# A change to a kernel

A Trainium2 kernel in raw Bass. Each change is traced through the code before it is run; then its result is given, and at the end why.

## The inputs

From the reference program:

~~~python
D_MODEL = 1024
BATCH = 1
SEQ = 256
DEPTH = 2
HEAD_DIM = 64
N_HEAD_SLOTS = D_MODEL // HEAD_DIM
MIX_WIDTH = N_HEAD_SLOTS * HEAD_DIM
HEADS_PER_MIXER = N_HEAD_SLOTS // 2
KV_HEADS = 2
GROUP = HEADS_PER_MIXER // KV_HEADS
HQ = HEADS_PER_MIXER * HEAD_DIM
KVW = KV_HEADS * HEAD_DIM
Q_BLOCK = 128
NSA_CMP_LEN = 32
NSA_CMP_STRIDE = 16
NSA_SEL_LEN = 64
NSA_SEL_TOP = 8
NSA_WINDOW = 512
NSA_FORCE = 1e4
SWA_WINDOW = 128
MOBA_BLOCK = 256
MOBA_TOP = 3
MOBA_Q_CHUNK = 32
REL_BUCKETS = 32
REL_MAX_DIST = 128
D_FF = ((8 * D_MODEL // 3 + 255) // 256) * 256
RMS_EPS = 1e-6
NEG = -1e30
AB_WIDTH = HQ + 6 * KVW + 3 * HEADS_PER_MIXER + HQ + 2 * KVW
CD_WIDTH = HQ + 2 * KVW + 3 * HQ
N_EVEN = (DEPTH + 1) // 2
N_ODD = DEPTH // 2
DEPTH_2 = 1
MIX_WIDTH_2 = D_MODEL
ATTN_WIDTH = MIX_WIDTH_2 // 2
N_Q_HEADS = ATTN_WIDTH // HEAD_DIM
N_KV_HEADS = 2
KV_WIDTH = N_KV_HEADS * HEAD_DIM
TOK_WIDTH = MIX_WIDTH_2 - ATTN_WIDTH
N_TOK_HEADS = TOK_WIDTH // HEAD_DIM
CHUNK = 128
def setup_inputs(seed=0):
    out = dict(first_inputs(seed))
    for name, value in second_inputs(seed + 1).items():
        if name != "x":
            out[name + "_2"] = value
    return out
def setup_inputs(seed=0):
    import zlib
    import numpy as np
    out = dict(_drawn_inputs(seed))
    spreads = {}
    factors = {'swa_sinks': 8.0,
     'b_ada_2': 5.744,
     'g_norm1_2': 5.083,
     'g_q_2': 8.0,
     'g_k_2': 8.0,
     'g_tok_v_2': 8.0,
     'b_s_2': 8.0,
     'g_attn_out_2': 7.397,
     'g_tok_out_2': 7.247,
     'g_norm2_2': 5.274,
     'b_conv_2': 8.0}
    for name, (base, spread) in spreads.items():
        noise = np.random.default_rng([zlib.crc32(name.encode()), seed]).standard_normal(out[name].shape)
        drawn = base * np.exp(spread * noise) if base else spread * noise
        out[name] = __import__('jax').numpy.asarray(drawn.astype(out[name].dtype))
    for name, factor in factors.items():
        out[name] = (out[name] * factor).astype(out[name].dtype)
    return out
~~~

## The kernel

This version passes the check below. Parts that the changes do not touch are left out, as marked.

~~~python
import math
from contextlib import ExitStack
import numpy as np
import concourse.bass as bass
from concourse import mybir
F32 = mybir.dt.float32
F32R = mybir.dt.float32r
ALU = mybir.AluOpType
ACT = mybir.ActivationFunctionType
AX = mybir.AxisListType.X
P = 128
D = 1024
KT = D // P
S = 256
# ... lines 15 to 33 left out
for _name, _n in (("ab", AB_UNITS), ("f0", FFN_UNITS), ("cd", CD_UNITS), ("f1", FFN_UNITS),
# ... lines 35 to 127 left out
def build_program(nc, A):
    with ExitStack() as ctx:
        def sb(name, shape, dt=F32):
# ... lines 131 to 182 left out
        bank = [ctx.enter_context(nc.psum_tensor(f"bank{i}", [P, 512], F32)) for i in range(8)]
# ... lines 184 to 219 left out
        misc_psum = sem("misc_psum")
        misc_taken = sem("misc_taken")
# ... lines 222 to 227 left out
        sc_ready = sem("sc_ready")
# ... lines 229 to 291 left out
        qk_ln = sem("qk_ln")
        tables_ready = sem("tables_ready")
        tok_mixed = sem("tok_mixed")
        qk_rot = sem("qk_rot")
        qk_done = sem("qk_done")
        tokv_ms = sem("tokv_ms")
        tokv_rstd = sem("tokv_rstd")
        tokv_ready = sem("tokv_ready")
        tok_psum = sem("tok_psum")
        tok_ready = sem("tok_ready")
        tokms = sem("tokms")
        tokrstd = sem("tokrstd")
        an_in = sem("an_in")
        an_out = sem("an_out")
        mixf_ready = sem("mixf_ready")
        mixH_ready = sem("mixH_ready")
        out_ready = sem("out_ready")
        out_stored = sem("out_stored")
# ... lines 310 to 323 stand in the diff
        SCALED0 = {"cd": 0, "sb": 18}
        NUNITS = {"cd": CD_UNITS, "sb": SB_UNITS}
        AB_PROJ = [0, 1, 2, 6, 7, 8, 9, 10, 11, 12, 13, 14, 15]
        AB_TILE = [0, 1, 2, 3, 5, 6, 7, 8, 4, 9, 10, 11, 12]
        AB_NUMBER = {e: n for n, e in enumerate(AB_PROJ)}
        AB_STEPS = 15
        AB_FILL = [[8], [9], [10], [], [11], [12], [13], [14], [15], [16], [17], [18], [19, 20], [21, 22], [23]]
        def ab_split(s):
            return min(29, max(e for fill in AB_FILL[:s + 1] for e in fill) + 5)
        def ab_jobs(s):
            return min(JOBS_END["ab"], JOBS_END["start"] + (24 * (s + 1) + 13) // 14)
        def ab_heads(s):
            t, tiles = (s // 2, ((5, 2, 0), (5, 3, 1))[s % 2]) if s < 8 else (s - 8, (9, 4, 2))
            return t, tiles[0] + t, tiles[1], tiles[2]
        def ab_head(b):
            s = b // 2
            return ab_heads(s)[0] + 4 * (b % 2)
        AB_FT_STEP = [5, 6, 7, 9, 10, 11, 12, 13]
        Y_BANK = {"ab": 2}
# ... lines 343 to 376 left out
        def gu_banks(phase, t):
            return (bank[0] if phase == "f0" and t == 0 else bank[4 + t % 2]), bank[7 - t % 2]
# ... lines 379 to 382 left out
        def proj_bank(phase, e):
            if phase == "ab":
# ... lines 385 to 398 left out
        TILE0 = {"f0": 0, "f1": FT, "f2": 2 * FT}
# ... lines 400 to 402 left out
        JOBS = [START_JOBS[q] + (acc0, START_JOBS[q][2]) for q in ON_VECTOR]
        JOBS_END = {"start": len(JOBS)}
        JOBS += [(1, k, n * D, acc0, n * D) for k in range(KT) for n in range(2)]
        JOBS_END["modA1"] = len(JOBS)
        JOBS += [(0, k, 2 * D, acc0, 2 * D) for k in range(KT)]
        JOBS_END["ab"] = len(JOBS)
        late_acc = strips[:, 6:8, :, :].rearrange("p a s j -> p (a s j)")
        def ffn_jobs(m):
            return ([(m + d, k, n * D, *((acc1, (n + 1) * D) if d == 1 else (acc0, n * D)))
                     for k in range(KT) for d in (1, 2) for n in range(2)]
                    + [(m, k, 2 * D, acc1, 0) for k in range(KT)])
        JOBS += ffn_jobs(1)
        JOBS_END["f0"] = len(JOBS)
        JOBS += [(2, k, 2 * D, acc0, 2 * D) for k in range(KT)]
        JOBS_END["cd"] = len(JOBS)
        JOBS += [(5, k, 2 * D, late_acc, 0) for k in range(KT)]
        JOBS_END["late"] = len(JOBS)
        JOBS += ffn_jobs(3)
        JOBS_END["f1"] = len(JOBS)
        JOBS += [(4, k, 2 * D, acc0, 2 * D) for k in range(KT)]
# ... lines 423 to 429 stand in the diff
        TAIL_JOBS = {16: 2, 17: 2, 18: 1, 19: 1, 20: 1, 21: 1}
        def jobs_of(phase, t):
            if phase == "f2":
                return 0
            return 2 if t < 16 else TAIL_JOBS[t]
        def mod_column(m, j):
            if j >= 16:
                a, at = (acc1, 0) if m in (1, 3) else ((late_acc, 0) if m == 5 else (acc0, 2 * D))
                j -= 16
            else:
                a, at = (acc1, D) if m in (2, 4) else (acc0, 0)
            return a[:, at + j * P:at + (j + 1) * P]
        strips_flat = strips[:, :, :, :].rearrange("p a s j -> p (a s j)")
        spare_job = strips[:, 4:6, :, :].rearrange("p a s j -> p (a s j)")
        third = [acc1[:, n * D:(n + 1) * D] for n in range(3)]
        start_slots = [raw[:, 4, :], raw[:, 5, :], otok[:, 0, :], sn[:, :, :].rearrange("p a b -> p (a b)"),
                       pr[:, :, :].rearrange("p a b -> p (a b)"), otok[:, 1, :], modbuf[:, 0, :], modbuf[:, 1, :],
# ... lines 447 to 450 left out
        def job_value(d):
            if d < JOBS_END["ab"]:
                return 16 * ((d - JOBS_END["start"]) // 2 + 1)
            return 16 * ((d - JOBS_END["ab"]) // 4 + 1)
        def job_buffer(d):
            if d < JOBS_END["start"]:
                q = ON_VECTOR[d]
                return start_slots[q], start_full[q], 16
            if d < JOBS_END["ab"]:
                return modbuf[:, d % 2, :], mod_full[d % 2], job_value(d)
            n = (d - JOBS_END["ab"]) % 4
# ... lines 462 to 469 left out
        FIDX = {"ab": 0, "f0": 1, "f1": 2, "f2": 3}
        def wait_y(eng, phase, b):
# ... lines 472 to 475 left out
            else:
                wait_unit(eng, 23 if phase == "ab" else BASE[phase] + 3 * FT - 1)
# ... lines 478 to 496 left out
        def _(sp):
# ... lines 498 to 510 left out
            def load_job(d):
                m, k, col, _, _ = JOBS[d]
                if d >= JOBS_END["ab"] + 4:
                    sp.wait_ge(mod_used, d - 3)
                elif JOBS_END["start"] + 2 <= d < JOBS_END["ab"] + 2:
# ... lines 516 to 523 left out
            class Cursor:
                job = JOBS_END["start"]
            def jobs_upto(n):
                while Cursor.job < n:
                    load_job(Cursor.job)
                    Cursor.job += 1
# ... lines 530 to 556 left out
            jobs_upto(JOBS_END["start"] + 2)
            for p in range(12, 14):
                load_unit(p)
            for s in range(AB_STEPS):
                if s == 1:
                    sp.wait_ge(misc_psum, misc["cmpk"] + 1)
# ... lines 563 to 568 left out
                jobs_upto(ab_jobs(s))
            def ffn(phase, m):
                base = BASE[phase]
                d0 = JOBS_END["sb"] if phase == "f2" else JOBS_END[phase] - 5 * KT
                def step(t, i=None):
# ... lines 574 to 576 left out
                    if i is None:
                        if u < FT:
                            jobs_upto(Cursor.job + jobs_of(phase, u))
# ... lines 580 to 589 left out
                jobs_upto(Cursor.job + jobs_of(phase, 0))
# ... lines 591 to 599 left out
            ffn("f0", 1)
            for e in range(2, CD_UNITS):
                load_unit(BASE["cd"] + e + RING)
                jobs_upto(cd_jobs(e))
            ffn("f1", 3)
            for e in range(2, SB_UNITS):
                load_unit(BASE["sb"] + e + RING)
                jobs_upto(JOBS_END["f1"] + min(KT, 2 * e // 3))
# ... lines 608 to 615 left out
        def _(pool):
# ... lines 617 to 619 left out
            pool.wait_ge(misc_taken, misc["mod0h"] + 1)
# ... lines 621 to 625 left out
        def _(act):
# ... lines 627 to 644 left out
            def split_upto(n):
                while hi.at < min(n, N_UNITS):
                    split_high(hi.at)
                    hi.at += 1
# ... lines 649 to 656 left out
                    ready(b)
                    if n == 0 and b >= 2:
                        act.wait_ge(sq_used, b - 1)
                    nc.scalar.activation(squares_buffer(n, b), src(b), ACT.Square).then_inc(sq_ready, 1)
            def norm_a(a):
                n = NORMS.index(f"A{a}")
                squares(n, lambda b: act.wait_ge(x_landed, 16) if a == 0 else act.wait_ge(x_ready, KT * (a - 1) + 2 * b + 2),
                        lambda b: xfl[:, b * 512:(b + 1) * 512])
                norm_rstd(n)
                if a == 0:
                    split_upto(2)
                    for k in range(KT):
                        act.wait_ge(hf_ready, k + 1)
                        if k == 0:
                            act.wait_ge(misc_taken, misc["mod0h"] + 1)
                        nc.scalar.activation(hH[:, k, 0:S], tt[:, k, :], ACT.Identity,
                                             bias=mv[:, 0, k:k + 1]).then_inc(hH_ready, 1)
            def shift_high(a):
# ... lines 675 to 681 stand in the diff
            def raw_square(a, b):
                nc.scalar.activation(squares_buffer(1, b), xfl[:, b * 512:(b + 1) * 512],
# ... lines 684 to 693 stand in the diff
                norm_rstd(n)
            def norm_b(i, phase):
                n = NORMS.index(f"B{i}")
                squares(n, lambda b: wait_y(act, phase, b), lambda b: bank[Y_BANK.get(phase, 0) + b][:, :])
                norm_rstd(n)
            def take_proj(phase, e, dst, scale=1.0, func=ACT.Copy):
                wait_unit(act, BASE[phase] + e)
                nc.scalar.activation(dst, proj_bank(phase, e)[:, 0:S], func, scale=scale).then_inc(proj_done, 1)
            def unit_column(phase, e, scale=1.0):
                wait_unit(act, BASE[phase] + e)
                nc.scalar.activation(ucol[:, e % 2:e % 2 + 1], proj_bank(phase, e)[:, S:S + 1], ACT.Copy,
                                     scale=scale).then_inc(ucol_ready, 1)
                split_upto(BASE[phase] + min(e + 6, NUNITS[phase] + 5 if phase == "cd" else 16))
                act.wait_ge(ucol_ready, SCALED0[phase] + e + 1)
                act.wait_ge(unit_scaled, SCALED0[phase] + e + 1)
            def finish_unit(phase, e, dst, func=ACT.Identity):
                nc.scalar.activation(dst, dst, func, bias=ucol[:, e % 2:e % 2 + 1]).then_inc(proj_done, 1)
            def exp_rows(a, buf, src_banks=None):
# ... lines 712 to 788 left out
            act.wait_ge(misc_psum, misc["table"] + 1)
            for n in range(2):
                nc.scalar.activation(pt[:, n, :], bank[n][:, :], ACT.Copy).then_inc(misc_taken if n else table_half, 1)
            act.wait_ge(table_half, 1)
            act.wait_ge(misc_taken, misc["table"] + 1)
# ... lines 794 to 796 left out
            split_upto(3)
# ... lines 798 to 827 left out
            def ab_take(e):
                n = AB_NUMBER[e]
                take_proj("ab", e, proj[:, AB_TILE[n], :], -0.125 if AB_TILE[n] >= 5 else 1.0)
            split_upto(6)
            for e in range(3):
# ... lines 833 to 837 left out
                split_upto(7 + e)
# ... lines 839 to 845 left out
            split_upto(11)
            ab_take(6)
            act.wait_ge(misc_psum, misc["gatesT"] + 1)
            nc.scalar.activation(small[:, 0:48], bank[7][:, 0:48], ACT.Exp, scale=-1.0).then_inc(misc_taken, 1)
            split_upto(12)
            ab_take(7)
            for s in range(AB_STEPS):
# ... lines 853 to 863 left out
                split_upto(ab_split(s))
# ... lines 865 to 877 left out
            split_upto(29)
            norm_b(0, "ab")
            raw_a(1, BASE["f0"])
            ffn("f0", 1)
# ... lines 882 to 903 left out
            split_upto(end + 5)
            norm_b(2, "cd")
            raw_a(3, BASE["f1"])
            ffn("f1", 3)
# ... lines 908 to 915 left out
                nc.scalar.activation(tt[:, n % 2, :], unit_tile("sb", e), ACT.Square,
                                     bias=ucol[:, e % 2:e % 2 + 1]).then_inc(qk_sq, 1)
                finish_unit("sb", e, unit_tile("sb", e))
# ... lines 919 to 927 left out
            def exp_pair(t):
                for j in range(2):
                    a = 32 + 2 * t + j
                    act.wait_ge(neg_ready, a + 1)
                    if t >= 1:
                        act.wait_ge(pt_psum, a - 1)
                    for q in range(QT):
                        last = nc.scalar.activation(pr[:, j, q * S:(q + 1) * S], bank[j][:, q * S:(q + 1) * S], ACT.Exp,
                                                    bias=nm[:, 32 + t + 4 * j, q:q + 1],
                                                    scale=qrs[:, t, 2 * q + j:2 * q + j + 1],
                                                    accum_out=sm[:, 32 + t + 4 * j, q:q + 1])
                    last.then_inc(prob_ready, 1)
            def copy_second(t):
                a = 32 + 2 * t + 1
                act.wait_ge(pt_psum, a + 1)
                if t >= 1:
                    act.wait_ge(pv_done, a - 1)
                nc.scalar.activation(pt[:, 1, :], bank[3][:, :], ACT.Copy).then_inc(pt_ready, 1)
# ... lines 946 to 954 left out
                finish_unit("sb", e, unit_tile("sb", e), ACT.Gelu_apprx_tanh)
# ... lines 956 to 963 left out
            finish_unit("sb", 10, unit_tile("sb", 10))
            qk_rs(1)
            qk_unit(2)
            tok_square(0)
            tok_square(1)
            exp_pair(0)
            qk_unit(3)
            tok_square(2)
            tok_square(3)
            qk_rs(2)
            copy_second(0)
            exp_pair(1)
            act.wait_ge(tokms, 1)
            link(nc.scalar.activation(lnms[:, :], bank[7][:, 0:S], ACT.Ln, bias=epst[:, 0:1], scale=1.0 / 512))
            nc.scalar.activation(lnms[:, :], lnms[:, :], ACT.Exp, scale=-0.5).then_inc(tokrstd, 1)
            qk_unit(4)
            mix_high(0)
            mix_high(1)
# ... lines 982 to 993 stand in the diff
                                          accum_out=small[:, 48 + q:49 + q]))
            link(nc.scalar.activation(small[:, 50:52], small[:, 48:50], ACT.Ln, bias=epst[:, 0:1], scale=1.0 / 512))
            nc.scalar.activation(small[:, 52:54], small[:, 50:52], ACT.Exp, scale=-0.5).then_inc(an_in, 1)
            split_upto(base + 23)
            mix_high(2)
# ... lines 999 to 1004 stand in the diff
                raw_high(5, 2 * b + 1)
                raw_square(5, b)
                split_upto(base + 25 + b)
            act.wait_ge(x_ready, 4 * KT + 6)
            raw_square(5, 2)
            split_upto(end + 5)
            wait_unit(act, end - 1)
            for k in range(4, KT):
                raw_high(5, k)
            raw_square(5, 3)
            split_upto(end + RING)
            norm_rstd(NORMS.index("A5"))
            ffn("f2", None)
            norm_a(6)
        @block.vector
        def _(dve):
            chain = Count(dve_done)
# ... lines 1022 to 1035 left out
            def split_upto(n):
                while lo.at < min(n, N_UNITS):
                    split_low(lo.at)
                    lo.at += 1
            def jobs_upto(n):
                while lo.job < n:
                    do_job(dve, V, lo.job)
                    lo.job += 1
            def take(name):
                dve.wait_ge(misc_psum, misc[name] + 1)
            def taken(ins):
                ins.then_inc(misc_taken, 1)
            def mod_vector(m, name, lo_, up):
# ... lines 1049 to 1053 left out
                dve.wait_ge(misc_taken, misc[name] + 1)
# ... lines 1055 to 1063 left out
            def mod_take(name):
                take(name)
                parts = MOD_COLUMNS[name]
                for m, lo_, up in parts:
                    last = V.tensor_tensor(mv[:, m, lo_:up], mod_bank(name)[:, lo_:up], modb[:, m, lo_:up], ALU.add)
                taken(last)
                dve.wait_ge(misc_taken, misc[name] + 1)
                for m, lo_, up in parts:
                    if lo_ <= KT < up:
                        w = normw[:, 2 * m if m < 4 else 8 + (m - 4), :]
                        V.scalar_tensor_tensor(out=sc1[:, m, :], in0=mv[:, m, KT:2 * KT], scalar=1.0, in1=w,
                                               op0=ALU.add, op1=ALU.mult).then_inc(sc_ready, 1)
                    elif up == 24 and m < 4:
                        link(V.tensor_tensor(gw1[:, m, :], mv[:, m, 2 * KT:24], normw[:, 2 * m + 1, :], ALU.mult))
                    elif up == 24:
                        link(V.tensor_copy(gw1[:, m, :], mv[:, m, 2 * KT:24]))
            def shift_low(a):
                dve.wait_ge(sc_ready, a)
# ... lines 1082 to 1092 left out
                for k in range(KT):
                    ins = V.scalar_tensor_tensor(out=tt[:, k, :], in0=x[:, k, :], scalar=scale[:, k:k + 1],
                                                 in1=rstd[:, :], op0=ALU.mult, op1=ALU.mult)
                    if k % 2 == 1:
                        ins.then_inc(out_ready, 1)
            def add_pair(n, b):
                buf = squares_buffer(n, b)
                dve.wait_ge(sq_ready, 4 * n + b + 1)
                V.tensor_tensor(buf[:, 0:S], buf[:, 0:S], buf[:, S:2 * S], ALU.add).then_inc(pair_ready, 1)
            def norm_b(i, m, a, late, base):
                n = NORMS.index(f"B{i}")
                for b in range(4):
                    add_pair(n, b)
                dve.wait_ge(rstd_ready, n + 1)
                done = []
                def scaled(b):
                    chain.inc(V.tensor_tensor(tt[:, 2 * b:2 * b + 2, :],
                                              bank[(2 if i == 0 else 0) + b][:, :].rearrange("p (k s) -> p k s", k=2),
# ... lines 1111 to 1124 stand in the diff
                    raw_low(a, 2 * b)
                    raw_low(a, 2 * b + 1)
                split_upto(base + RING)
            def residual(phase, m, b):
                wait_y(dve, phase, b)
                for k in range(2 * b, 2 * b + 2):
                    V.scalar_tensor_tensor(out=x[:, k, :], in0=bank[b][:, (k % 2) * S:(k % 2 + 1) * S],
                                           scalar=gw1[:, m, k:k + 1], in1=x[:, k, :],
                                           op0=ALU.mult, op1=ALU.add).then_inc(x_ready, 1)
            def take_unit(phase, e, scale=1.0):
                dve.wait_ge(ucol_ready, SCALED0[phase] + e + 1)
                if e == 0:
                    dve.wait_ge(rstd_ready, NORMS.index("A2" if phase == "cd" else "A4") + 1)
                n = VALUES[phase].get(e)
                if n is not None and n not in (0, 1, 5, 6):
                    dve.wait_ge(v_turned, n - 1)
                dst, src = unit_tile(phase, e), proj_bank(phase, e)[:, 0:S]
                if scale == 1.0:
                    ins = V.tensor_tensor(dst, src, rstd[:, :], ALU.mult)
                else:
                    ins = V.scalar_tensor_tensor(out=dst, in0=src, scalar=scale, in1=rstd[:, :], op0=ALU.mult, op1=ALU.mult)
                ins.then_inc(unit_scaled, 1)
            def values(n):
# ... lines 1148 to 1184 left out
            def ffn(phase, m):
                base = BASE[phase]
                g0 = TILE0[phase]
                d0 = JOBS_END["sb"] if phase == "f2" else JOBS_END[phase] - 5 * KT
                def job(n, t, i):
                    if i is None:
                        if n < jobs_of(phase, t):
                            jobs_upto(lo.job + 1)
# ... lines 1193 to 1259 left out
                if phase == "f1":
# ... lines 1261 to 1278 left out
            jobs_upto(8)
            mod_vector(0, "mod0s", 8, 16)
            jobs_upto(9)
            dve.wait_ge(rstd_ready, 1)
            def scaled(b):
                for k in range(2 * b, 2 * b + 2):
                    last = V.scalar_tensor_tensor(out=tt[:, k, :], in0=x[:, k, :], scalar=sc1[:, 0, k:k + 1],
                                                  in1=rstd[:, :], op0=ALU.mult, op1=ALU.mult)
                    last.then_inc(hf_ready, 1)
            scaled(0)
            scaled(1)
            jobs_upto(10)
            scaled(2)
            scaled(3)
            split_upto(1)
            jobs_upto(JOBS_END["start"])
            split_upto(2)
# ... lines 1296 to 1301 left out
            split_upto(6)
# ... lines 1303 to 1349 left out
            split_upto(7)
# ... lines 1351 to 1353 left out
            split_upto(9)
            take("gates")
            taken(V.tensor_copy(gates_f, bank[7][0:24, 0:S]))
            split_upto(11)
            dve.wait_ge(misc_taken, misc["gatesT"] + 1)
            link(V.tensor_scalar(small[:, 0:48], small[:, 0:48], 1.0, None, ALU.add))
            link(V.reciprocal(gt[:, :, :].rearrange("p q n -> p (q n)"), small[:, 0:48]))
            split_upto(12)
            dve.wait_ge(strips_landed, 16 * (P // COPIES))
            for s in range(AB_STEPS):
# ... lines 1364 to 1380 left out
                split_upto(ab_split(s))
# ... lines 1382 to 1388 left out
                if s == 3:
# ... lines 1390 to 1396 left out
                    dve.wait_ge(misc_taken, misc["cscore"] + 1)
# ... lines 1398 to 1414 left out
                jobs_upto(ab_jobs(s))
            split_upto(29)
            mod_take("modA1")
            norm_b(0, 0, 1, "modG0", BASE["f0"])
            ffn("f0", 1)
            mod_take("modA2")
            norm_b(1, 1, 2, "modG1", BASE["cd"])
            base = BASE["cd"]
            end = base + CD_UNITS
            for e in range(18):
# ... lines 1425 to 1427 left out
                split_upto(min(base + e + 6, end + 5))
                if e - 1 in VALUES["cd"]:
                    values(VALUES["cd"][e - 1])
                jobs_upto(cd_jobs(e))
# ... lines 1432 to 1466 left out
            mod_take("modA3")
            oT_low(0)
            for e in range(18, CD_UNITS):
                split_upto(base + e + 5)
                jobs_upto(cd_jobs(e))
            split_upto(end + 5)
            norm_b(2, 2, 3, "modS3", BASE["f1"])
            ffn("f1", 3)
            mod_take("modA4")
            norm_b(3, 3, 4, "modG3", BASE["sb"])
# ... lines 1477 to 1536 left out
            def sb_unit(e):
                take_unit("sb", e)
                split_upto(base + min(e + 6, 14))
            link(V.tensor_scalar(qgain[:, 0:1], param("gqk")[:, 0:1], 0.125, None, ALU.mult))
            for e in range(8):
# ... lines 1542 to 1556 left out
                jobs_upto(JOBS_END["f1"] + 2 * e // 3)
# ... lines 1558 to 1565 left out
            token_mixed(0)
            sb_unit(11)
            values(9)
            token_mixed(1)
            pair_max(0)
            sb_unit(12)
            token_mixed(2)
            token_mixed(3)
            rope(2)
            copy_first(0)
            mod_take("modA5")
            split_upto(base + 15)
            pair_max(1)
            token_scaled()
            sb_unit(13)
            mix_low(0)
            mix_low(1)
            rope(3)
# ... lines 1584 to 1609 stand in the diff
                for k in range(2):
                    last = V.tensor_scalar(sn[:, b, k * S:(k + 1) * S], bank[4 + b][:, k * S:(k + 1) * S],
                                           gout[:, 2 * b + k:2 * b + k + 1], None, ALU.mult)
# ... lines 1613 to 1618 stand in the diff
                residual("sb", 4, b)
                for k in {0: (0, 1), 1: (2, 3), 3: (4, 5, 6, 7)}.get(b, ()):
                    raw_low(5, k)
            ffn("f2", 5)
            for b in range(4):
                residual("f2", 5, b)
                if b >= 1:
                    add_pair(NORMS.index("A6"), b - 1)
            add_pair(NORMS.index("A6"), 3)
            norm_a(6)
        @block.tensor
        def _(pe):
            mm = nc.tensor.matmul
            def unit_ready(p, i=None):
                c, n = cls(p)
                pe.wait_ge(lo_ready[c], n if i is None else i * 2 + n)
            def three(out, lhs_h, lhs_l, rhs_h, rhs_l, start, stop):
                mm(out, lhs_h, rhs_h, start=start, stop=False, skip_group_check=True)
                mm(out, lhs_h, rhs_l, start=False, stop=False, skip_group_check=True)
                return mm(out, lhs_l, rhs_h, start=False, stop=stop, skip_group_check=True)
            def misc_free(name):
                if misc[name] > 0:
                    pe.wait_ge(misc_taken, misc[name])
            def sum_square(n, b):
                if b == 0 and n >= 1:
                    pe.wait_ge(rstd_ready, n)
                buf = squares_buffer(n, b)
                if n in PAIRED:
                    pe.wait_ge(pair_ready, 4 * PAIRED.index(n) + b + 1)
                    mm(bank[6][:, 0:S], ones, buf[:, 0:S], start=(b == 0), stop=(b == 3),
                       skip_group_check=True).then_inc(sq_used, 1)
                    return
                pe.wait_ge(sq_ready, 4 * n + b + 1)
                mm(bank[6][:, 0:S], ones, buf[:, 0:S], start=(b == 0), stop=False, skip_group_check=True)
                mm(bank[6][:, 0:S], ones, buf[:, S:2 * S], start=False, stop=(b == 3),
                   skip_group_check=True).then_inc(sq_used, 1)
            def norm_sums(name):
# ... lines 1656 to 1662 stand in the diff
                    for j in range(lo_, up):
                        last = mm(mod_bank(name)[:, j:j + P], mod_column(m, j), ones, start=True, stop=True,
                                  skip_group_check=True)
                last.then_inc(misc_psum, 1)
            def project(phase, e):
                p = BASE[phase] + e
                if e >= 4:
                    pe.wait_ge(unit_scaled, SCALED0[phase] + (e - 3 if e < 6 else e - 1))
                unit_ready(p)
                slot = p % RING
                H3 = wH[:, slot, :].rearrange("p (k n) -> p k n", k=KT)
                L3 = wL[:, slot, :].rearrange("p (k n) -> p k n", k=KT)
                out = proj_bank(phase, e)[:, 0:HW]
                for k in range(KT):
                    last = three(out, H3[:, k], L3[:, k], hH[:, k], hL[:, k], k == 0, k == KT - 1)
                last.then_inc(unit_used[p % 3], 1)
            def first_pair(p0, outs, a, width):
                n = NORMS.index(f"A{a}")
                slots = [(p0 + e) % RING for e in range(2)]
                for e in range(2):
                    unit_ready(p0 + e)
                if a >= 1:
                    pe.wait_ge(misc_taken, misc[FIRST_AFTER[a]] + 1)
                for k in range(KT):
                    pe.wait_ge(h_ready, KT * a + k + 1)
                    for e in range(2):
                        cols = slice(k * P, (k + 1) * P)
                        last = three(outs[e][:, 0:width], wH[:, slots[e], cols], wL[:, slots[e], cols],
                                     hH[:, k, 0:width], hL[:, k, 0:width], k == 0, k == KT - 1)
                        if k == KT - 1:
                            last.then_inc(unit_used[(p0 + e) % 3], 1)
                    if a >= 1 and k in (3, 5):
                        sum_square(n, (k - 3) // 2)
# ... lines 1696 to 1702 stand in the diff
                    pe.wait_ge(proj_done, PROJ0[phase] + e + 1)
                    if n not in (0, 1, 5, 6, 9):
                        pe.wait_ge(v_ready, n - 1)
                    for q in range(QT):
                        last = nc.tensor.transpose(turn_bank(n)[:, q * P:(q + 1) * P],
                                                   sq[:, n % 2, q * P:(q + 1) * P], ident)
                    last.then_inc(v_turned, 1)
            def y_unit(phase, m, p):
                unit_ready(p)
                slot = p % RING
                H3 = wH[:, slot, :].rearrange("p (k n) -> p k n", k=KT)
                L3 = wL[:, slot, :].rearrange("p (k n) -> p k n", k=KT)
                out = bank[m // 2][:, (m % 2) * S:(m % 2 + 1) * S]
                for k in range(KT):
                    if m == 0 and k % 2 == 0:
                        pe.wait_ge(oT_ready, k // 2 + 1)
                    last = three(out, H3[:, k], L3[:, k], hH[:, k, 0:S], hL[:, k, 0:S], k == 0, k == KT - 1)
                last.then_inc(unit_used[p % 3], 1)
# ... lines 1721 to 1759 left out
            def turn_otok(phase_n):
                pe.wait_ge(otok_ready, phase_n)
                for b in range(4):
                    if b == 3:
                        pe.wait_ge(misc_taken, misc["modA3"] + 1)
# ... lines 1765 to 1770 left out
            def keep_clock(bk, n):
                for _ in range(n):
                    mm(bk[:, 384:512], ident, ones, start=True, stop=True, skip_group_check=True)
            def ffn(phase, a):
# ... lines 1775 to 1818 left out
                if phase != "f2":
                    mod_sum({"f0": "modA2", "f1": "modA4"}[phase])
# ... lines 1821 to 1857 left out
            keep_clock(bank[5], 6)
            mod_products((9, 11))
            keep_clock(bank[5], 12)
            mod_products((13,))
            keep_clock(bank[5], 12)
            misc_free("mod0h")
            pe.wait_ge(mod_used, JOBS_END["start"])
            start_columns(0).then_inc(misc_psum, 1)
            keep_clock(bank[5], 6)
# ... lines 1867 to 1882 left out
            def ab_project(e):
# ... lines 1884 to 1890 left out
                for k in range(KT):
                    last = three(proj_bank("ab", e)[:, 0:S], H3[:, k], L3[:, k], hH[:, k, 0:S], hL[:, k, 0:S], k == 0,
# ... lines 1893 to 1940 left out
            def ab_pv(s):
# ... lines 1942 to 1946 left out
                if s == 2:
                    pe.wait_ge(misc_taken, misc["cscore"] + 1)
# ... lines 1949 to 2000 left out
            for s in range(AB_STEPS):
# ... lines 2002 to 2017 left out
                for n, e in enumerate(AB_FILL[s]):
                    if e < 16:
                        ab_project(e)
                    else:
                        if e == 23:
                            mod_sum("modA1")
# ... lines 2024 to 2030 left out
                    mm(bank[7][:, 0:P], const("select", NCMP), vcs[0:NCMP, :], start=True, stop=True).then_inc(misc_psum, 1)
                if 1 <= s <= 8:
                    if s == 5:
                        pe.wait_ge(cmp_weighed, 1)
                        pe.wait_ge(pt_ready, 8)
                        for q in range(QT):
                            last = nc.tensor.transpose(bank[3][:, q * P:(q + 1) * P], cp[:, q * P:(q + 1) * P], ident)
                        last.then_inc(pcT_psum, 1)
                    ab_turn(2 * s - 2)
                    if s == 5:
                        pe.wait_ge(pcT_ready, 1)
                    ab_turn(2 * s - 1)
                if 2 <= s <= 8:
                    ab_pv(s - 2)
                for f in range(4):
                    if AB_FT_STEP[f] == s:
                        ab_compressed(f)
# ... lines 2048 to 2058 stand in the diff
                bk = bank[5]
                if h >= 1:
                    pe.wait_ge(zabs_ready, h)
                mm(bk[:, 0:S], k[:, 0:P], q, start=True, stop=True, skip_group_check=True)
                mm(bk[:, S:3 * P], k[:, P:S], q[:, P:S], start=True, stop=True,
                   skip_group_check=True).then_inc(z_psum, 1)
            pe.wait_ge(con_landed, 32)
            base = BASE["cd"]
            for e in range(18):
                if e == 16:
                    pe.wait_ge(proj_done, PROJ0["cd"] + 15)
                    scores(24, 0, 0, 4)
                if e == 17:
                    pe.wait_ge(proj_done, PROJ0["cd"] + 16)
                    stick_z(0)
                if e == 0:
                    first_pair(base, (bank[4], bank[5]), 2, HW)
                elif e >= 2:
# ... lines 2077 to 2096 left out
            for s in range(H + 2):
# ... lines 2098 to 2101 left out
                if 1 <= s <= H:
                    if s == 1:
                        pe.wait_ge(misc_taken, misc["modG1"] + 1)
                    transposes(24 + s - 1, 3)
                    stick_suffix(s - 1)
                if s == 2:
                    pe.wait_ge(v_ready, 5)
                if s >= 2:
                    pv(24 + s - 2, s - 2, 0, 0)
                    stick_out(s - 2)
            pe.wait_ge(fw_ready, H)
            mod_sum("modA3")
            turn_otok(1)
            for m in range(KT):
                y_unit("cd", m, base + 18 + m)
            norm_sums("B2")
            mod_sum("modS3")
            keep_clock(bank[5], 6)
# ... lines 2120 to 2126 stand in the diff
                if n == 0:
                    pe.wait_ge(tables_ready, 2)
                if n == 2:
                    pe.wait_ge(v_ready, 10)
                pe.wait_ge(proj_done, PROJ0["sb"] + (9, 10, 12, 13, 14)[n])
                mm(bk[:, 0:S], rot_k if n == 0 else const("rot"), tile, start=True, stop=True,
                   skip_group_check=True).then_inc(qk_rot, 1)
                pe.wait_ge(qk_sq, n + 1)
                if n == 0:
                    last = mm(bk[:, S:2 * S], const("blockones"), tt[:, 0, :], start=True, stop=True,
                              skip_group_check=True)
                else:
                    for q in range(QT):
                        last = mm(bk[:, S + 2 * q:S + 2 * q + 2], tt[:, n % 2, q * P:(q + 1) * P],
                                  const("blockones").rearrange("p (g d) -> p d g", g=2)[:, 0], start=True, stop=True,
                                  skip_group_check=True)
                last.then_inc(qk_ms, 1)
            def pair_scores(t):
# ... lines 2145 to 2211 left out
            token_mix(3)
            qk_sums(2)
            pair_turn(0)
            mod_sum("modA5")
            pair_scores(1)
            pe.wait_ge(tok_ready, 4)
            pe.wait_ge(misc_taken, misc["modA5"] + 1)
            for t in range(4):
                last = mm(bank[7][:, 0:S], ones, tok_squares[t], start=(t == 0), stop=(t == 3), skip_group_check=True)
            last.then_inc(tokms, 1)
            project("sb", 13)
            pair_pv(0)
            qk_sums(3)
            pair_turn(1)
            qk_sums(4)
            pair_scores(2)
            pair_pv(1)
            mod_sum("modG5")
# ... lines 2230 to 2243 stand in the diff
                                f = 2 * b + n
                                last = nc.tensor.transpose(bank[4 + b][:, n * S + q * P:n * S + (q + 1) * P],
# ... lines 2246 to 2251 stand in the diff
            norm_sums("A6")
def kernel(**inputs):
    import concourse.bacc as _bacc
    from concourse.bass_utils import run_bass_kernel_spmd as _run
    a = {k: np.asarray(v) for k, v in inputs.items()}
    heads = [n for t in range(4) for n in (t, t + 4)]
    paired = np.concatenate([np.arange(h * HD, (h + 1) * HD) for h in heads])
    units = np.zeros((N_UNITS, P, UW), np.float32)
    def columns(at, w, cols):
        for n in range(len(cols) // P):
            sel = w[:, cols[n * P:(n + 1) * P]]
            units[at + n] = sel.reshape(KT, P, P).transpose(1, 0, 2).reshape(P, UW)
        return at + len(cols) // P
    r = np.arange
    w = a["w_in_ab"][0]
    cuts = dict(zip(("qa", "kc", "vc", "ks", "vs", "kw", "vw", "ga", "qb", "kb", "vb"),
                    np.cumsum([0, 512, 128, 128, 128, 128, 128, 128, 24, 512, 128])))
    p = BASE["ab"]
# ... lines 2270 to 2295 left out
    for name, wi, wo in (("f0", a["ffn_w_in"][0], a["ffn_w_out"][0]), ("f1", a["ffn_w_in"][1], a["ffn_w_out"][1]),
# ... lines 2297 to 2358 left out
~~~

## The check

Each version is built for the chip and then run in the instruction-level simulator with its race detector on. The run must end, and the outputs must be finite and agree with the reference within bounds. A version can fail by a data race, a semaphore race, a deadlock, NaN or inf, wrong values, a read of memory that it has not written, or a refusal by the build. The simulator fills memory that was never written with NaN and refuses most reads of bytes that still belong to an earlier tile.

## Change 1, to the kernel above

~~~diff
--- before.py
+++ after.py
@@ -310,14 +310,16 @@
         PAIRED = [1, 3, 5, 7, 10]
         NORMS = ["A0", "B0", "A1", "B1", "A2", "B2", "A3", "B3", "A4", "A5", "A6"]
         MISC = ["table", "mod0s", "mod0h", "bc", "gates", "gatesT", "cmpk", "cmpv", "vrep", "cscore",
-                "modA1", "modG0", "modA2", "modG1", "modA3", "modS3", "modA4", "modG3", "modA5", "modG5", "modG4"]
-        MOD_COLUMNS = {"modA1": ((1, 0, 16),), "modG0": ((0, 16, 24),), "modA2": ((2, 0, 16),), "modG1": ((1, 16, 24),),
-                       "modA3": ((3, 8, 16), (2, 16, 24)), "modS3": ((3, 0, 8),), "modA4": ((4, 0, 16),),
-                       "modG3": ((3, 16, 24),), "modA5": ((5, 0, 16),), "modG5": ((5, 16, 24),),
+                "modA1", "modG0", "modS1", "modA2", "modG1", "modS2", "modA3", "modS3", "modA4", "modG3", "modS4",
+                "modA5", "modG5", "modG4"]
+        MOD_COLUMNS = {"modA1": ((1, 8, 16),), "modG0": ((0, 16, 24),), "modS1": ((1, 0, 8),),
+                       "modA2": ((2, 8, 16),), "modG1": ((1, 16, 24),), "modS2": ((2, 0, 8),),
+                       "modA3": ((3, 8, 16), (2, 16, 24)), "modS3": ((3, 0, 8),), "modA4": ((4, 8, 16),),
+                       "modG3": ((3, 16, 24),), "modS4": ((4, 0, 8),), "modA5": ((5, 0, 16),), "modG5": ((5, 16, 24),),
                        "modG4": ((4, 16, 24),)}
-        SHIFT_OF = {1: "modA1", 2: "modA2", 3: "modS3", 4: "modA4", 5: "modA5"}
+        SHIFT_OF = {1: "modS1", 2: "modS2", 3: "modS3", 4: "modS4", 5: "modA5"}
         def mod_bank(name):
-            return bank[{"modA1": 6, "modG5": 4, "modG4": 5}.get(name, 7)]
+            return bank[{"modA1": 6, "modS1": 1, "modS2": 5, "modS4": 5, "modG5": 4}.get(name, 7)]
         misc = {name: i for i, name in enumerate(MISC)}
         PROJ0 = {"ab": 0, "cd": 13, "sb": 31}
         NPROJ = {"ab": 13, "cd": 18, "sb": 14}
@@ -423,7 +425,8 @@
         JOBS_END["sb"] = len(JOBS)
         def cd_jobs(e):
             return JOBS_END["f0"] + min(2 * e // 3 if e < 18 else e - 7, 2 * KT)
-        JOBS_FOR = {"modA1": JOBS_END["modA1"], "modG0": JOBS_END["ab"], "modA2": JOBS_END["f0"] - KT,
+        JOBS_FOR = {"modA1": JOBS_END["modA1"], "modG0": JOBS_END["ab"], "modS1": JOBS_END["modA1"],
+                    "modA2": JOBS_END["f0"] - KT, "modS2": JOBS_END["f0"] - KT, "modS4": JOBS_END["f1"] - KT,
                     "modG1": JOBS_END["f0"], "modA3": JOBS_END["cd"], "modS3": JOBS_END["cd"],
                     "modA4": JOBS_END["f1"] - KT, "modG3": JOBS_END["f1"], "modA5": JOBS_END["f1"],
                     "modG5": JOBS_END["late"], "modG4": JOBS_END["sb"]}
@@ -675,7 +678,6 @@
                 act.wait_ge(misc_taken, misc[SHIFT_OF[a]] + 1)
                 nc.scalar.activation(hH[:, :, S:HW], bcast(mv[:, a, 0:KT].unsqueeze(2), [P, KT, 2]),
                                      ACT.Copy).then_inc(sh_ready, 1)
-                act.wait_ge(sc_ready, a)
             def raw_high(a, k):
                 act.wait_ge(x_ready, KT * (a - 1) + k + 1)
                 nc.scalar.activation(hH[:, k, 0:S], x[:, k, :], ACT.Copy, scale=sc1[:, a, k:k + 1]).then_inc(hH_ready, 1)
@@ -684,10 +686,12 @@
                                      ACT.Square).then_inc(sq_ready, 1)
             def raw_a(a, base):
                 n = NORMS.index(f"A{a}")
-                shift_high(a)
+                act.wait_ge(sc_ready, a)
                 act.wait_ge(sq_used, 4 * n)
                 for b in range(4):
                     raw_high(a, 2 * b)
+                    if b == 0:
+                        shift_high(a)
                     raw_high(a, 2 * b + 1)
                     raw_square(a, b)
                 split_upto(base + RING)
@@ -982,12 +986,13 @@
             qk_rs(3)
             copy_second(1)
             qk_rs(4)
+            exp_pair(2)
+            copy_second(2)
+            split_upto(base + 17)
+            exp_pair(3)
             split_upto(base + 18)
-            exp_pair(2)
+            copy_second(3)
             split_upto(base + 20)
-            copy_second(2)
-            exp_pair(3)
-            copy_second(3)
             act.wait_ge(otok_ready, 2)
             for q in range(QT):
                 link(nc.scalar.activation(sn[:, q, :], otok[:, q, 0:512], ACT.Square,
@@ -999,6 +1004,7 @@
             mix_high(3)
             split_upto(base + 24)
             shift_high(5)
+            act.wait_ge(sc_ready, 5)
             act.wait_ge(sq_used, 4 * NORMS.index("A5"))
             for b in range(2):
                 raw_high(5, 2 * b)
@@ -1111,14 +1117,20 @@
                                               bcast(rstd[:, :].unsqueeze(1), [P, 2, S]), ALU.mult))
                     done.append(chain.n)
                 scaled(0)
-                scaled(1)
-                mod_take(late)
+                if late != SHIFT_OF[a]:
+                    mod_take(late)
+                else:
+                    scaled(1)
+                    mod_take(late)
                 for b in range(4):
                     dve.wait_ge(chain.sem, done[b])
                     for k in range(2 * b, 2 * b + 2):
                         V.scalar_tensor_tensor(out=x[:, k, :], in0=tt[:, k, :], scalar=gw1[:, m, k:k + 1],
                                                in1=x[:, k, :], op0=ALU.mult, op1=ALU.add).then_inc(x_ready, 1)
                     if b == 0:
+                        if late != SHIFT_OF[a]:
+                            scaled(1)
+                            mod_take(SHIFT_OF[a])
                         shift_low(a)
                     if b < 2:
                         scaled(b + 2)
@@ -1584,26 +1596,26 @@
             copy_first(1)
             rope(4)
             pair_max(2)
-            split_upto(base + 18)
-            jobs_upto(JOBS_END["sb"])
             copy_first(2)
             pair_max(3)
             mod_take("modG5")
-            split_upto(base + 20)
+            split_upto(base + 17)
             copy_first(3)
             dve.wait_ge(prob_ready, 40)
             row_factor(32, None)
+            split_upto(base + 18)
             dve.wait_ge(pv_done, 40)
             for q in range(QT):
                 ins = V.tensor_tensor(otok[:, q, 0:512].rearrange("p (h d) -> p h d", d=HD),
                                       bank[6 + q][:, :].rearrange("p (h d) -> p h d", d=HD),
                                       bcast(rg[:, :, q:q + 1], [P, H, HD]), ALU.mult)
             ins.then_inc(otok_ready, 1)
-            mod_take("modG4")
+            jobs_upto(JOBS_END["sb"] - 2)
             dve.wait_ge(an_in, 1)
             for q in range(QT):
                 V.tensor_scalar(otok[:, q, 0:512], otok[:, q, 0:512], small[:, 52 + q:53 + q], None,
                                 ALU.mult).then_inc(an_out, 1)
+            jobs_upto(JOBS_END["sb"])
             split_upto(base + 22)
             for b in range(2):
                 dve.wait_ge(oT_psum, 4 + b + 1)
@@ -1613,6 +1625,7 @@
                 last.then_inc(mixf_ready, 1)
             mix_low(2)
             mix_low(3)
+            mod_take("modG4")
             shift_low(5)
             for b in range(4):
                 split_upto(min(base + 24 + b, end + 5))
@@ -1656,7 +1669,7 @@
                 for b in range(4):
                     sum_square(NORMS.index(name), b)
             def mod_sum(name):
-                if name not in ("modG5", "modG4"):
+                if name not in ("modG5", "modG4", "modS1", "modS2", "modS4"):
                     misc_free(name)
                 pe.wait_ge(mod_used, JOBS_FOR[name])
                 for m, lo_, up in MOD_COLUMNS[name]:
@@ -1696,7 +1709,7 @@
                 if a >= 1:
                     sum_square(n, 2)
                     sum_square(n, 3)
-            FIRST_AFTER = {1: "modG0", 2: "modG1", 3: "modS3", 4: "modG3", 5: "modG4"}
+            FIRST_AFTER = {1: "modS1", 2: "modS2", 3: "modS3", 4: "modS4", 5: "modG4"}
             def turn_values(phase, e):
                 n = VALUES[phase].get(e)
                 if n is not None:
@@ -2048,11 +2061,13 @@
             pe.wait_ge(misc_taken, misc["modA1"] + 1)
             norm_sums("B0")
             mod_sum("modG0")
-            keep_clock(bank[1], 6)
+            mod_sum("modS1")
+            keep_clock(bank[1], 3)
             ffn("f0", 1)
             norm_sums("B1")
             mod_sum("modG1")
-            keep_clock(bank[5], 6)
+            mod_sum("modS2")
+            keep_clock(bank[5], 3)
             def stick_z(h):
                 r = slice((h % 2) * HD, (h % 2 + 1) * HD)
                 q, k = proj[r, 5 + h // 2, :], proj[r, 9 + h // 2, :]
@@ -2120,7 +2135,8 @@
             ffn("f1", 3)
             norm_sums("B3")
             mod_sum("modG3")
-            keep_clock(bank[5], 6)
+            mod_sum("modS4")
+            keep_clock(bank[5], 3)
             def qk_sums(n):
                 tile = proj[:, K_AND_Q[n], :]
                 bk = qk_bank(n)
@@ -2230,14 +2246,13 @@
             pair_turn(2)
             pair_scores(3)
             pair_pv(2)
-            mod_sum("modG4")
             pair_turn(3)
             pair_pv(3)
             pe.wait_ge(pt_ready, 40)
             for i in range(4):
                 if i == 3:
                     pe.wait_ge(an_out, 2)
-                    pe.wait_ge(misc_taken, misc["modG4"] + 1)
+                    pe.wait_ge(misc_taken, misc["modG5"] + 1)
                     for b in range(2):
                         for n in range(2):
                             for q in range(QT):
@@ -2246,6 +2261,7 @@
                                                            otok[:, q, f * P:(f + 1) * P], ident)
                         last.then_inc(oT_psum, 1)
                 token_out(i, base + 14 + i)
+            mod_sum("modG4")
             for b in range(4):
                 attention_out(b, base + 18 + b)
             ffn("f2", 5)
~~~

### Trace

1. Hunks in order.
 - MISC gains modS1, modS2, modS4. modA1, modA2 and modA4 shrink to columns 8–16. SHIFT_OF and mod_bank change: modS1 in bank 1, modS2 and modS4 in bank 5, modG4 from bank 5 to bank 7.
 - JOBS_FOR gains three entries.
 - ACT: shift_high loses its sc_ready wait; raw_a takes that wait and calls shift_high after raw_high 0. The order of exp_pair, copy_second and the splits changes. shift_high(5) is followed by its own sc_ready wait.
 - DVE: norm_b delays scaled(1) and adds mod_take(SHIFT_OF[a]). Splits and jobs move later in the sb phase, and modG4 is taken after mix_low(3).
 - PE: misc_free is skipped for the new names and FIRST_AFTER changes. modS1, modS2 and modS4 are summed after modG0, modG1 and modG3, each followed by `keep_clock(..., 3)`. modG4 is summed after token_out, and the transposes wait for modG5 instead.

2. Semaphore numbering. PE sums run modA1, modG0, modS1, modA2 (inside ffn f0), modG1, modS2, modA3, modS3, modA4, modG3, modS4, modA5, modG5, modG4, which is MISC order. DVE takes: modA1; norm_b(0) takes modG0, then `mod_take(SHIFT_OF[1])` = modS1; modA2; modG1, modS2; modA3. norm_b(2) has late = "modS3" = SHIFT_OF[3], so it takes once. Then modA4, modG3, modS4, modA5, modG5, modG4. The counts of misc_psum and misc_taken agree.

3. sc_ready count. `if lo_ <= KT < up` with (8, 16) gives 8 <= 8 < 16, one increment per modA as before. The S entries (0, 8) fail both branches: 8 < 8 is false and up is not 24. For them mod_take only adds into mv and signals taken. The wait removed from shift_high stands in both callers before any sc1 read.

4. Sources of the S sums. modS1 is m=1, j 0–7, so acc0[0:1024]; the jobs that reuse acc0[0:2D] are the d=2 ones of ffn_jobs(1), which DVE starts in ffn("f0"), after norm_b has waited for modS1. modS2 reads acc1[D:2D], written by the d=1, n=0 jobs, with JOBS_FOR equal to f0 − KT; the next jobs that write it are in f1. modS4 reads the same range, filled by m=4 in f1; the sb jobs go to acc0[2D:]. These sources are ordered.

5. Could the new norm_b and raw_a deadlock? For a=1, ACT's raw_high(1,0) needs x_ready 1, which DVE gives in b=0. shift_high then waits for modS1 taken; DVE goes on to scaled(1) and mod_take(modS1), which needs only a PE sum issued before PE's first_pair. shift_low follows. PE's first_pair waits for modS1 taken. No cycle. done[1] exists before b=1 uses it, because scaled(1) ran in b=0.

6. Could the late jobs stall the SP queue? The sb jobs are eight. DVE's loop does `jobs_upto(JOBS_END["f1"] + 2 * e // 3)`, which at e=7 has done four. SP's load of the eighth waits for `mod_used` at d − 3, meaning jobs through d − 4, the fourth. All loads therefore issue, and unit loads behind them are not held. PE's modG4 sum waits for all sb jobs, which DVE finishes right after its an_out increments, and those come after an_in from ACT. DVE's oT_psum wait is met by transposes issued before that sum. No cycle is visible. The bodies of the split and unit waits are left out.

7. modG4 in bank 7. The earlier reader is DVE's `bank[6 + q]` into otok. PE reaches the sum after `pe.wait_ge(an_out, 2)`, which follows those reads on DVE through otok_ready and an_in. first_pair for f2 writes gu_banks("f2", 0) = banks 4 and 7 only after modG4 is taken. Bank 4 is protected before the transposes by the modG5 wait, and bank 5 no longer holds modG4. This place is closed.

8. Bank use of modS1. mod_sum("modS1") writes bank 1, columns j to j+127 for j 0–7, so columns 0–134, and increments misc_psum to misc["modS1"]+1. The next PE instructions are `keep_clock(bank[1], 3)`, each `mm(bk[:, 384:512], ident, ones, start=True, ...)`, with no wait and no increment. DVE's mod_take waits `misc_psum, misc[name] + 1` and reads `mod_bank(name)[:, lo_:up]`, which is bank 1, columns 0–7. Does anything order that read against the three keep_clock matmuls?

9. The semaphore is attached to the last mod_sum matmul. The keep_clock matmuls are issued behind it and may still be running or not begun when DVE's wait is met. DVE also waits for rstd_ready, but that depends on norm_sums("B0"), issued still earlier on PE. In the other direction, PE waits for modS1 taken only in first_pair, after keep_clock. So PE writes of bank 1 and a DVE read of bank 1 have no order.

10. Columns 384–511 and 0–7 do not overlap, and a start clears bits, not data, so values would survive by address. But the Trainium skill's PSUM page says a TensorE write and a VectorE read in one bank × quadrant at the same time raise PSUM_COLLISION, disjoint columns included, and that PSUM must be guarded by bank. Both accesses span all 128 partitions. The unchanged code keeps to such a guard: DVE's take_unit reads columns 0:S only after ucol_ready, set by ACT's read of column S in that same bank.

11. The same pattern recurs. `mod_sum("modS2")` writes bank 5 and is followed by `keep_clock(bank[5], 3)`; so is `mod_sum("modS4")`. Before the change these fillers wrote bank 5 or bank 1 while the sum just made sat in bank 7, so no reader shared the bank. The two remaining fillers of this kind, after modS3, still differ in bank (7 against 5).

12. How close in time? DVE reaches mod_take(modS1) after scaled(0), modG0 and two x updates, while three 128-column matmuls take well under a microsecond. On one usual schedule they may not actually coincide. A detector that asks for an order, not a coincidence, still finds none.

13. Weighing. Numbering, sources, waits for jobs and bank 7 hold. The one fault on the printed lines is the unguarded sharing of a bank between keep_clock and mod_take, first at modS1 in bank 1, then twice in bank 5. No wrong value or hang is expected from it. The forecast is a PSUM bank conflict reported as a data race; the doubt is whether the check judges by bank order or by overlapping bytes.

Verdict before the run: it fails with a data race (chance of passing: 37 in 100).

### Result

The version failed with a data race.

~~~text
PsumBankConflict: PSUM bank conflict (core 0): DVE READ(bank1) and the earlier PE WRITE(bank1) both use PSUM bank 1, partitions 0-31, and nothing orders them: the earlier instruction is PE instruction #1026 and engine DVE is only synchronized with PE instructions through #1023.
Prior Instruction I-5951 :  PE Matmult out=[dt.float32@bank1_set+384:[[512, 128], [1, 128]]] in=[dt.float32@con_set+128:[[1834, 128], [1, 128]], dt.float32@con_set:[[1834, 128], [1, 128]]] start_tensor_calc=True stop_tensor_calc=True tile_size=(128, 128) tile_position=(0, 0) 
Current Instruction I-3142 : DVE TensorTensor wait:S[misc_psum]>=13 out=[dt.float32@mv_set+24:[[144, 128], [1, 8]]] in=[dt.float32@bank1_set:[[512, 128], [1, 8]], dt.float32@par_set+40:[[1274, 128], [1, 8]]] op=AluOpType.add  update:S[misc_taken]++1
~~~

## Trying a fix

Steps 8 to 11 found it: PE #1026 is the last `keep_clock(bank[1], 3)` matmul, while `S[misc_psum]>=13` covers PE only through #1023, modS1's last. The fillers can be moved ahead of the signalled sum; the same holds in bank 5 for modS2 and modS4.

~~~diff
--- before.py
+++ after.py
@@ -2062,11 +2062,11 @@
             norm_sums("B0")
             mod_sum("modG0")
+            keep_clock(bank[1], 3)
             mod_sum("modS1")
-            keep_clock(bank[1], 3)
             ffn("f0", 1)
             norm_sums("B1")
             mod_sum("modG1")
+            keep_clock(bank[5], 3)
             mod_sum("modS2")
-            keep_clock(bank[5], 3)
             def stick_z(h):
                 r = slice((h % 2) * HD, (h % 2 + 1) * HD)
@@ -2136,6 +2136,6 @@
             norm_sums("B3")
             mod_sum("modG3")
+            keep_clock(bank[5], 3)
             mod_sum("modS4")
-            keep_clock(bank[5], 3)
             def qk_sums(n):
                 tile = proj[:, K_AND_Q[n], :]
~~~

Each filler now stands before the sum whose last matmul raises misc_psum, so the awaited count covers both, and `first_pair` writes only after misc_taken. The fillers follow modG0, modG1 and modG3 as before the change, so older readers stay ordered. No count moves. The remaining risk is a second fault hidden behind this early stop, likely in the reordered sb phase with its left-out lines. Chance of passing: 83 in 100.

The patched version passed the check.

The run confirms that, with the fillers ahead of the sums, the check finds no bank conflict at modS1, modS2 or modS4; the patched version was not run on a chip. The patch cures the fault and adds no wait. It gives up filler between each of these sums and the wait for misc_taken in `first_pair`. The modS2 and modS4 moves were not tested alone. No other printed filler needs mending.

## Why change 1 failed

Two engines' accesses to one PSUM bank × quadrant need an order even in disjoint columns, and a count raised by a matmul says nothing of matmuls queued behind it. The message and the PSUM page of the Trainium skill give the bank rule. Before the change, the sums ahead of these fillers sat in bank 7, while the fillers wrote bank 1 or 5.

On hardware, if the accesses coincide, that page gives PSUM_COLLISION and mostly wrong data for the reader.

The trace in hindsight. Steps 8 and 9 decided it, and step 2 gives the order of MISC from which the awaited count follows.

Step 11 is false in "The two remaining fillers of this kind, after modS3": one `keep_clock(bank[5], 6)` is printed after modS3.

Step 12's "well under a microsecond" is an estimate that no run timed. Step 13's "No wrong value or hang is expected from it" is too mild about values: a read that collides can return wrong data on a chip. Step 6 left the split and unit waits open, as their bodies are not printed; the patched version passed with them.

The doubt in step 13 is settled: the column ranges do not overlap, and the check still objected, naming the bank and partitions 0-31, so it does not judge by overlapping bytes.

To carry over. When a PSUM sum is moved to another bank, check every later matmul on the PE queue that writes that bank in a 32-partition quadrant that the reader of the sum touches, filler included, against that reader: an increment on the sum's last matmul does not cover matmuls issued after it, even in disjoint columns.
